# Residual trunk alternating recurrent mixing and windowed attention, each with a squared-ReLU MLP

A Trainium2 kernel in Tile, and a series of changes to it. Each change is traced through the code, then its result is given.

The kernel walks `depth` layers over a 1024 by 1024 residual stream; even layers call `rec_mix`, odd layers call `attention`, and each is followed by `out_proj` and `mlp`. Operands are split into a high and a low `F32R` part, and the tensor engine sums the cross products in PSUM, while the scalar and vector engines evacuate, normalise and split again. In attention, `unit` handles four heads of one 128-query block: scores against two or three key blocks, a softmax with a sink column, transposes of the weights, and a product with values held as high and low halves. Tiles come from tagged pools (`x` and `y` with eight slots, `w1` with three, PSUM as `m0` and `m1` with two banks each and `aux` with four). Tile derives the semaphores from the tile accesses, and a tile waits for its slot until the earlier holder's readers are done.

## The inputs

The reference program's inputs, by name, type and shape:

~~~text
x: float32 [1, 1024, 1024]
norm_g: float32 [2, 4, 1024]
rec_w_in: float32 [1, 1024, 3584]
rec_conv_w: float32 [1, 4, 512]
rec_conv_b: float32 [1, 512]
rg_w_r: float32 [1, 2, 4, 128, 128]
rg_b_r: float32 [1, 2, 512]
rg_w_i: float32 [1, 2, 4, 128, 128]
rg_b_i: float32 [1, 2, 512]
rg_lambda: float32 [1, 2, 512]
hgrn_lb_logits: float32 [2, 1, 512]
hgrn_norm_g: float32 [1, 512]
rec_w_out: float32 [1, 1024, 1024]
att_w_qkv: float32 [1, 1024, 1536]
att_sinks: float32 [1, 16]
att_w_o: float32 [1, 1024, 1024]
mlp_w1: float32 [2, 1024, 4096]
mlp_w2: float32 [2, 4096, 1024]
~~~

## The kernel

This version passes the check below. Parts that the changes do not touch are left out, as marked.

~~~python
from contextlib import ExitStack, contextmanager
import concourse.bass as bass
import concourse.tile as tile
from concourse import mybir
from concourse.masks import make_identity
from concourse._compat import with_exitstack
F32 = mybir.dt.float32
F32R = mybir.dt.float32r
BF16 = mybir.dt.bfloat16
U32 = mybir.dt.uint32
AF = mybir.ActivationFunctionType
ALU = mybir.AluOpType
AX = mybir.AxisListType
PSUM = bass.MemoryType.PSUM
DRAM = bass.MemoryType.DRAM
P = 128
D = 1024
S = 1024
KT = D // P
NB = S // P
DFF = 4 * D
EPS = 1e-6
DA = D // 2
DB = D // 2
HEADS = 4
HD = 64
NQ = 16
NKV = 4
GRP = NQ // NKV
TINY = 2.0 ** -60
ATT_ORDER = ("K00 Q010 Q000 K01 Q011 Q001 V00 !U00 !U01 !U02 V01 !U03 Q100 !U06 Q110 !U04 "
# ... lines 32 to 34 left out
REC_ORDER = ("X0 X1 L0 X2 A3 L1 X3 G0 L2 L3 V0 Q1 Q0 Z1 "
             "Z0 S0 z0 s0 z1 !O0 V1 S1 s1 Z3 Q2 G1 !O1 V2 "
             "Z2 G2 S2 z2 s2 !O2 z3 V3 Q3 S3 G3 s3 O3")
TABLES = {
# ... lines 39 to 46 left out
def trunk_kernel(ctx, tc, x, norm_g, rec_w_in, rec_conv_w, rec_conv_b, rg_w_r, rg_b_r, rg_w_i,
# ... lines 48 to 50 left out
    V, A, G, T, Y = nc.vector, nc.scalar, nc.gpsimd, nc.tensor, nc.sync
    cst = ctx.enter_context(tc.tile_pool(name="cst", bufs=1))
    xp = ctx.enter_context(tc.tile_pool(name="xp", bufs=8))
    yp = ctx.enter_context(tc.tile_pool(name="yp", bufs=8))
    wp = ctx.enter_context(tc.tile_pool(name="wp", bufs=2))
    dr = ctx.enter_context(tc.tile_pool(name="dr", bufs=1, space=DRAM))
    ident = cst.tile([P, P], F32, name="ident")
    make_identity(nc, ident)
    psum = ctx.enter_context(tc.tile_pool(name="psum", bufs=1, space=PSUM))
    mm_state = {"n": 0, "att": False}
    def mm_ps(tag="mm"):
        if tag == "mm":
            mm_state["n"] += 1
            tag = "m0" if mm_state["att"] else f"m{mm_state['n'] % 2}"
        elif tag == "s":
            tag = "m1"
        return psum.tile([P, 512], F32, tag=tag, name=tag, bufs=4 if tag == "aux" else 2)
    @contextmanager
    def phase(name, **kw):
        with tc.tile_pool(name=name, bufs=1, **kw) as pool:
            mm_state["att"] = name == "att"
            yield pool
    def split(hi, lo, src, eng=None):
        A.activation(hi, src, AF.Copy)
        (eng or V).tensor_tensor(lo, src, hi, op=ALU.subtract)
    def load_split(dram_view, shape, pool, tag, bufs):
        raw = wp.tile(shape, F32, tag="raw", name="raw")
        Y.dma_start(raw, dram_view)
        both = pool.tile(shape[:1] + [2] + shape[1:], F32R, tag=tag, name=tag + "hl", bufs=bufs)
        hi, lo = both[:, 0], both[:, 1]
        split(hi, lo, raw, G if mm_state.get('pool_lo') else None)
        return hi, lo
    ahead = {}
    def load_w1(w, c0):
        if (id(w.tensor), c0, w.offset) in ahead:
            return ahead.pop((id(w.tensor), c0, w.offset))
        return load_split(w[:, c0:c0 + P].rearrange("(k p) c -> p k c", p=P), [P, KT, P], wp, "w1", 3)
    def prefetch(jobs):
        for w, c0 in jobs:
            ahead[id(w.tensor), c0, w.offset] = load_w1(w, c0)
    def proj(xt, w, half, fine=False):
        xh, xl = xt
        wh, wl = w
# ... lines 94 to 102 left out
        return o
    def run_slabs(xt, jobs, fine=False):
        for hf in range(2):
            for w, evac in jobs:
                evac(hf, proj(xt, w, hf, fine))
    def rsqrt_mean(pool, ss, n, cnt, tag, act):
        def small(t):
            return pool.tile([P, n], F32, tag=tag + t, name=t, bufs=3)
        ms, y, e, r = (small(t) for t in "myer")
        V.tensor_scalar(ms, ss, 1.0 / cnt, EPS, op0=ALU.mult, op1=ALU.add)
        act(y, ms, AF.Ln)
        act(y, y, AF.Exp, scale=-0.5)
        V.tensor_tensor(e, y, y, op=ALU.mult)
        V.tensor_tensor(e, e, ms, op=ALU.mult)
        V.tensor_scalar(e, e, -0.5, 1.5, op0=ALU.mult, op1=ALU.add)
        V.tensor_tensor(r, y, e, op=ALU.mult)
        return r
    def rsqrt_neg2(pool, src, tag, junk=None):
        def small(t):
            return pool.tile([P, 1], F32, tag=tag + t, name=t, bufs=3)
        if junk is None:
            junk = pool.tile([P, D], BF16, tag="junk", name="junk", bufs=1)
        ss, ms, sq, y, e, r = (small(t) for t in "amsyer")
        A.activation(junk, src, AF.Square, accum_out=ss)
        V.tensor_scalar(ms, ss, 1.0 / D, EPS, op0=ALU.mult, op1=ALU.add)
        mm_state["sqrt"] = A.activation(sq, ms, AF.Sqrt)
# ... lines 129 to 132 left out
    def x_tile(name, dt=F32R):
        return xp.tile([P, 4, 512], dt, tag="x", name=name)
    class Acts:
        def __init__(self, strassen):
            self.strassen = strassen
            self.h, self.l, self.f = ([[None, None], [None, None]] for _ in range(3))
        def __iter__(self):
            return iter((self.h, self.l))
        def blocks(self, sh):
            for i in range(2):
                if not (self.strassen and sh):
                    self.h[i][sh], self.l[i][sh] = x_tile(f"xh{i}{sh}"), x_tile(f"xl{i}{sh}")
                if self.strassen:
                    self.f[i][sh] = x_tile(f"xf{i}{sh}", F32)
    def load_g(pool, layer, j):
        g = pool.tile([P, D], F32, tag="g", name="g", bufs=2)
        Y.dma_start(g, norm_g[layer, j, :].partition_broadcast(P))
        V.tensor_scalar(g, g, -0.5, None, op0=ALU.mult)
        return g
    def normed(pool, hb, g, hg):
        r = rsqrt_neg2(pool, hb, "rp", hg)
        V.scalar_tensor_tensor(hg, hb, r[:, 0:1], g, op0=ALU.mult, op1=ALU.mult)
    def turned(hg, i):
        pt = mm_ps("aux")
        for k in range(4):
            T.transpose(pt[:, k * P:(k + 1) * P], hg[:, (4 * i + k) * P:(4 * i + k + 1) * P], ident)
        return pt.rearrange("p (k c) -> p k c", k=4)
    def block_cols(b):
        return slice((b % 4) * P, (b % 4) * P + P)
    def prep(hg, xt, b):
        sh, blk = b // 4, block_cols(b)
        if b % 4 == 0:
            xt.blocks(sh)
        for i in range(2):
            p4 = turned(hg, i)
            hi, lo = xt.h[i][sh][:, :, blk], xt.l[i][sh][:, :, blk]
            A.activation(hi, p4, AF.Copy)
            V.tensor_tensor(lo, p4, hi, op=ALU.subtract)
            if xt.strassen:
                A.activation(xt.f[i][sh][:, :, blk], p4, AF.Copy)
    def g2_block(b, hids, ws, evac):
        n3 = 3 * len(hids)
        for c in range(2):
            o = mm_ps()
            n = 0
            for (hh, hl), (wh, wl) in zip(hids, ws):
                for p_, q_ in ((hh, wh), (hh, wl), (hl, wh)):
                    T.matmul(o, p_[:, b * P:(b + 1) * P], q_[:, c * 512:(c + 1) * 512],
                             start=(n == 0), stop=(n == n3 - 1))
                    n += 1
            ins = evac(slice(c * 512, (c + 1) * 512), o)
        return ins
    def make_tail(pool, acc, h_src, h_dst, layer, j_post, nxt, nbuf, mb):
        g_post = load_g(pool, layer, j_post)
        state = {}
        if nxt is not None:
            state["g"] = load_g(pool, *nxt)
            state["xt"] = Acts(nxt[1] == 2)
        def add_norm(b, after):
            m = acc[b]
            hb = pool.tile([P, D], F32, tag="hb", name="hb", bufs=nbuf)
            Y.dma_start(hb, h_src[b * P:(b + 1) * P, :])
            mg = pool.tile([P, D], F32, tag="mg", name="mg", bufs=mb)
# ... lines 196 to 198 left out
            if after is not None and nxt is None:
                tc.add_manual_dep(ins.ins, after.ins.name,
                                  mybir.DependencyInfo(mybir.DependencyClass.NoSync, mybir.DependencyReason.DATA),
                                  reason="evacuate the next block first")
            Y.dma_start(h_dst[b * P:(b + 1) * P, :], hb)
            if nxt is not None:
                normed(pool, hb, state["g"], m)
        def turn(b):
            if nxt is not None:
                prep(acc[b], state["xt"], b)
        return add_norm, turn, state
    def out_proj(ys, w, h_src, h_dst, layer, nxt, pre):
        hid = {}
        def two(k):
            t = xp.tile([P, 2, S], F32R, tag="x", name=f"hx{k}")
            hid[k] = (t[:, 0, :], t[:, 1, :])
            split(*hid[k], ys[k])
        def load_wo(k, pool, tag, bufs):
            return load_split(w[k * P:(k + 1) * P, :], [P, D], pool, tag, bufs)
        def copy(sl, o):
            return A.activation(acc[b][:, sl], o, AF.Copy)
        def add(sl, o):
            return V.tensor_tensor(acc[b][:, sl], o, acc[b][:, sl], op=ALU.add)
        for k in range(4):
            two(k)
        acc = {b: yp.tile([P, D], F32, tag="y", name=f"acc{b}") for b in range(4, NB)}
        ws = [load_wo(k, wp, "w1", 3) for k in range(3)] + [load_wo(3, xp, "x", 8)]
        for b in range(4, NB):
            g2_block(b, [hid[k] for k in range(4)], ws, copy)
        with phase("op") as pool:
            for k in (4, 5):
                two(k)
            for k in (6, 7):
                hid[k] = tuple(pool.tile([P, S], F32R, tag="hid", name=f"hid{v}", bufs=4) for v in "hl")
                split(*hid[k], ys[k])
            ws += [load_wo(k, pool, "wo", 4) for k in range(4, KT)]
            acc.update({b: yp.tile([P, D], F32, tag="y", name=f"acc{b}") for b in range(4)})
            add_norm, turn, st = make_tail(pool, acc, h_src, h_dst, layer, 1, nxt, 3, 2)
            for b in range(NB):
                if b < 4:
                    ins = g2_block(b, [hid[k] for k in range(KT)], ws, copy)
                else:
                    ins = g2_block(b, [hid[k] for k in range(4, KT)], ws[4:], add)
                if b >= 1:
                    add_norm(b - 1, ins)
                if b == 3:
                    prefetch(pre)
                if b == 4:
                    turn(0)
                if 4 <= b < 7:
                    turn(b - 3)
            add_norm(NB - 1, None)
        return st["xt"], acc
    n_pair = DFF // (2 * P)
    chunk_pairs = [range(1, 5), range(5, 8), range(8, 11), range(11, 14)]
    first_pair, last_pairs = 0, (14, 15)
    hid_d = {2 * p + e: dr.tile([P, S], F32, name=f"hid{2 * p + e}") for p in (first_pair, *last_pairs) for e in range(2)}
    hs_d = [{i: dr.tile([len(ps), P, 512], F32, name=f"hs{c}_{i}") for i in range(1, 8)}
            for c, ps in enumerate(chunk_pairs)]
    place = {p: (c, p - ps[0]) for c, ps in enumerate(chunk_pairs) for p in ps}
    def mlp(xt, hgs, layer, h_src, h_dst, nxt, pre):
        w1, w2 = mlp_w1[layer], mlp_w2[layer]
        f32 = lambda t: t.bitcast(F32)
        def strassen_in(pool):
            raws, ops, sums = {}, {}, {}
            def load(p):
                if p < 2:
                    t = pool.tile([P, KT, 2 * P], F32, tag="x" + "hl"[p] + "_7", name="raw2")
                else:
                    t = xp.tile([P, KT, 2 * P], F32, tag="x", name="raw2")
                Y.dma_start(t, w1[:, 2 * p * P:2 * (p + 1) * P].rearrange("(k p) c -> p k c", p=P))
                raws[p] = [t[:, :, 0:P], t[:, :, P:2 * P]]
            def put(p, i, hl):
                ops[p, i] = hl
            def pre_a(p):
                wh, wl = load_w1(w1, 2 * p * P)
                put(p, 1, (wh[:, 0:4], wl[:, 0:4]))
                put(p, 2, (wh[:, 4:8], wl[:, 4:8]))
            def quarters(p):
                r1, r2 = raws[p]
                return r1[:, 0:4], r1[:, 4:8], r2[:, 0:4], r2[:, 4:8]
            def sums1(p):
                a11, a12, a21, a22 = quarters(p)
                t = wp.tile([P, 2, 4, P], F32, tag="raw", name="s12")
                sums[p, 5], sums[p, 6] = t[:, 0], t[:, 1]
                V.tensor_tensor(t[:, 0], a21, a22, op=ALU.add)
                V.tensor_tensor(t[:, 1], t[:, 0], a11, op=ALU.subtract)
            def sums2(p):
                a11, a12, a21, a22 = quarters(p)
                t = wp.tile([P, 4, P], F32, tag="raw", name="s4")
                sums[p, 3] = t
                V.tensor_tensor(t, a12, sums[p, 6], op=ALU.subtract)
                V.tensor_tensor(a21, a11, a21, op=ALU.subtract)
            def lead_sums(p):
                a11, a12, a21, a22 = quarters(p)
                t = wp.tile([P, 4, P], F32, tag="raw", name="s1")
                sums[p, 5], sums[p, 6], sums[p, 3] = t, a11, a12
                V.tensor_tensor(t, a21, a22, op=ALU.add)
                V.tensor_tensor(a21, a11, a21, op=ALU.subtract)
                V.tensor_tensor(a11, t, a11, op=ALU.subtract)
                V.tensor_tensor(a12, a12, a11, op=ALU.subtract)
            def half(p, e, i, j):
                t = wp.tile([P, 2, KT, P], F32R, tag="w1", name="w1hl", bufs=3)
                h, l = t[:, 0], t[:, 1]
                split(h, l, raws[p][e])
                put(p, i, (h[:, 0:4], l[:, 0:4]))
                put(p, j, (h[:, 4:8], l[:, 4:8]))
            def sum_op(p, i):
                t = pool.tile([P, 2, 4, P], F32R, tag="ws", name="ws", bufs=3)
                split(t[:, 0], t[:, 1], sums.pop((p, i)))
                put(p, i, (t[:, 0], t[:, 1]))
            def prep_step(p, slot):
                if p >= n_pair:
                    return
                if slot == 2:
                    sums1(p)
                elif slot == 3:
                    sums2(p)
                    if p >= lead:
                        half(p, 0, 1, 2)
                elif slot == 4:
                    sum_op(p, 6)
                elif slot == 5:
                    half(p, 1, 7, 4)
                elif slot == 6:
                    sum_op(p, 5)
                    sum_op(p, 3)
            acts = {1: (xt.h[0][0], xt.l[0][0]), 2: (xt.h[1][0], xt.l[1][0])}
            def act_tiles(i):
                acts[i] = tuple(pool.tile([P, 4, 512], F32R, tag=f"x{v}_{i}", name=f"x{v}_{i}") for v in "hl")
            b11, b21 = xt.f[0][0], xt.f[1][0]
            def turn_far(b):
                blk = block_cols(b)
                h3, l3 = (t[:, :, blk] for t in acts[3])
                p4 = turned(hgs[b], 0)
                V.tensor_tensor(t1[:, :, blk], p4, b11[:, :, blk], op=ALU.subtract)
                p4 = turned(hgs[b], 1)
                A.activation(h3, p4, AF.Copy)
                V.tensor_tensor(l3, p4, h3, op=ALU.subtract)
                V.tensor_tensor(t2[:, :, blk], p4, t1[:, :, blk], op=ALU.subtract)
            def product(o, p, i, first, last):
                (ah, al), (bh, bl) = ops.pop((p, i)), acts[i]
                n = 0
                for k in range(4):
                    for a, b in ((ah, bh), (ah, bl), (al, bh)):
                        T.matmul(o, a[:, k, :], b[:, k, :], start=(first and n == 0), stop=(n == 11),
                                 skip_group_check=not first)
                        n += 1
            banks, temps, outs = {}, {}, {}
            half_s = (slice(0, 512), slice(512, 1024))
            def relu2(p, h, s, src):
                c = outs[p][h][:, half_s[s]]
                A.activation(c, c if src is None else src, AF.Relu)
                A.activation(c, c, AF.Square)
            def p1(p):
                banks[p, "a"] = mm_ps("aux")
                product(banks[p, "a"], p, 1, True, False)
                t = temps[p] = yp.tile([P, S], F32, tag="y", name="u")
                A.activation(t[:, half_s[0]], banks[p, "a"], AF.Copy)
            def p2(p):
                product(banks[p, "a"], p, 2, False, True)
                outs[p] = [yp.tile([P, S], F32, tag="y", name="hid0")]
                relu2(p, 0, 0, banks.pop((p, "a")))
            def store(p):
                t = temps[p]
                u2, u3 = t[:, half_s[0]], t[:, half_s[1]]
                c = lambda h, s: outs[p][h][:, half_s[s]]
                if p not in place:
                    for h in (1, 0):
                        Y.dma_start(hid_d[2 * p + h], outs[p][h])
# ... lines 369 to 371 left out
                s1, s2, s4 = u2, u3, yp.tile([P, 512], F32, tag="y", name="s4")
# ... lines 373 to 378 left out
            def side_by_side(p, i):
                t = temps[p]
                u2, u3 = t[:, half_s[0]], t[:, half_s[1]]
                c = lambda h, s: outs[p][h][:, half_s[s]]
                o = banks[p] if i == 4 else mm_ps({3: "m1", 5: "m0", 6: "aux", 7: "m1"}[i])
                banks[p] = o
                product(o, p, i, i != 4, True)
                if i == 3:
                    A.activation(c(0, 1), o, AF.Copy)
                elif i == 5:
                    outs[p].append(yp.tile([P, S], F32, tag="y", name="hid1"))
# ... lines 390 to 403 left out
            def rest(p, slot):
# ... lines 405 to 407 left out
                if slot == 1:
                    banks[p, "b"] = mm_ps("aux")
                    product(banks[p, "b"], p, 6, True, True)
                    V.tensor_tensor(u2, banks.pop((p, "b")), u2, op=ALU.add)
                elif slot == 3:
                    banks[p, "c"] = mm_ps("m0")
                    product(banks[p, "c"], p, 7, True, False)
                    V.tensor_tensor(u3, banks[p, "c"], u2, op=ALU.add)
                elif slot == 4:
                    banks[p, "d"] = mm_ps("m1")
                    product(banks[p, "d"], p, 5, True, False)
                    outs[p].append(yp.tile([P, S], F32, tag="y", name="hid1"))
                    V.tensor_tensor(c(1, 1), banks[p, "d"], u3, op=ALU.add)
                elif slot == 5:
                    product(banks[p, "c"], p, 4, False, True)
                    V.tensor_tensor(c(1, 0), banks.pop((p, "c")), u2, op=ALU.add)
                    relu2(p, 1, 1, None)
                elif slot == 6:
                    product(banks[p, "d"], p, 3, False, True)
                    V.tensor_tensor(c(0, 1), banks.pop((p, "d")), u2, op=ALU.add)
                    relu2(p, 1, 0, None)
                    relu2(p, 0, 1, None)
                    store(p)
            lead, both = 3, (0, 1)
            for p in range(lead):
                pre_a(p)
            for p in both:
# ... lines 435 to 499 left out
            def evac(sl, o):
                dst = acc[b][:, sl]
                if first:
                    return A.activation(dst, o, AF.Copy)
                return V.tensor_tensor(dst, o, dst, op=ALU.add)
# ... lines 505 to 515 left out
        def split_in_place(h, l):
            A.activation(h, f32(l), AF.Copy)
            V.tensor_tensor(l, f32(l), h, op=ALU.subtract)
        def plain_hid(j, t):
            h, l = t[:, 0], t[:, 1]
            Y.dma_start(f32(l), hid_d[j])
            return h, l
        def plain_w2(j, t):
            raw = wp.tile([P, D], F32, tag="raw", name="raw")
            Y.dma_start(raw, w2[j * P:(j + 1) * P, :])
            split(t[:, 0], t[:, 1], raw)
            return t[:, 0], t[:, 1]
        def hl_tile(pool, tag, **kw):
            return pool.tile([P, 2, S], F32R, tag=tag, name=tag + "hl", **kw)
        ORDER = (1, 6, 2, 7, 5, 4, 3)
        def strassen_out(pool):
            qt = pool.tile([P, 4, 512], F32, tag="f", name="q", bufs=6)
            seq = [(c, i) for c in range(len(chunk_pairs)) for i in ORDER]
            src, ops = {}, {}
            def tile_n(where, tag, dt, name, n, **kw):
                return where.tile([P, 4, 512], dt, tag=tag, name=name, **kw)[:, 0:n]
# ... lines 537 to 590 left out
            def finish():
                for m in range(4):
                    q = qt[:, m, :]
                    V.tensor_tensor(acc[m][:, 512:1024], acc[m][:, 512:1024], q, op=ALU.add)
                for m in range(4):
                    t = acc[4 + m].rearrange("p (e c) -> p e c", e=2)
                    q = qt[:, m:m + 1, :].to_broadcast([P, 2, 512])
                    V.tensor_tensor(t, t, q, op=ALU.add)
# ... lines 599 to 601 left out
        with phase("mlp2", reuse_waits="tile") as pool:
# ... lines 603 to 610 left out
            acc += [yp.tile([P, D], F32, tag="y", name=f"acc{b}") for b in range(NB)]
# ... lines 612 to 616 left out
            def last_ops(j):
                hids[j] = plain_hid(j, hl_tile(pool, "f", bufs=6))
                split_in_place(*hids[j])
                i = js.index(j)
                tiles[j] = hids[j], plain_w2(j, hl_tile(wp, "w1", bufs=3) if i < 2 else hl_tile(pool, "f", bufs=6))
# ... lines 622 to 636 left out
    def rec_mix(xt, r):
        w_in = rec_w_in[r]
        ys = [yp.tile([P, S], F32, tag="y", name=f"y{i}") for i in range(KT)]
        with phase("rec") as pool:
            def small(name, n):
                return pool.tile([P, n], F32, name=name)
            def h512(name, bufs=1):
                return pool.tile([P, 512], F32, tag=name, name=name, bufs=bufs)
            def t4(name, bufs=1, shape=(P, S)):
                return pool.tile(list(shape), F32, tag=name, name=name, bufs=bufs)
# ... lines 647 to 700 left out
            for d in range(2):
                m = pool.tile([P, P], F32, name=f"msk{d}")
# ... lines 703 to 708 left out
            for d in range(2):
                for hf in range(2):
                    a_ = pool.tile([P, 4, P], F32, name=f"att{d}{hf}")
# ... lines 712 to 715 left out
            def link(ins):
                if chain:
                    tc.add_manual_dep(ins.ins, chain[-1].ins.name,
                                      mybir.DependencyInfo(mybir.DependencyClass.NoSync, mybir.DependencyReason.DATA),
                                      reason="activation table order")
                chain.append(ins)
            def tab(out_, in_, func, **kw):
                if TABLES[func] != now[0]:
                    now[0] = TABLES[func]
                    link(A.preload_act_table_set(now[0]))
                link(A.activation(out_, in_, func, **kw))
            halves = [slice(0, 512), slice(512, 1024)]
            def rg_lru(hb, xa):
                wg = pool.tile([P, 2, 2, P], F32, tag="wg", name="wg", bufs=1)
# ... lines 730 to 737 left out
                xh, xl = (pool.tile([P, S], F32R, tag=f"st{v}", name=f"xc{v}", bufs=1) for v in range(2))
                V.tensor_copy(xh, xc)
                V.tensor_tensor(xl, xc, xh, op=ALU.subtract)
                gh, gl = (pool.tile([P, 2, 2, P], F32R, tag=t, name=t, bufs=1) for t in ("kd", "kt"))
# ... lines 742 to 776 left out
            def hg_f(c, zps):
                sp, km = h512("sp", 4), h512("km", 4)
                tab(sp, zps, AF.Sigmoid)
                V.tensor_scalar(sp, sp, omlb[:, c:c + 1], lb[:, c:c + 1], op0=ALU.mult, op1=ALU.add)
                V.tensor_scalar(km, sp, -1.0, 1.0, op0=ALU.mult, op1=ALU.add)
                g2 = h512("g2", 4)
                V.tensor_scalar(g2, sp, 1.0 / TINY, 1.0, op0=ALU.mult, op1=ALU.min)
                V.tensor_scalar(sp, sp, TINY, None, op0=ALU.max)
                return sp, km, g2
            def hg_cum(d, sp, g2):
                tab(sp, sp, AF.Ln)
                tab(g2, g2, AF.Ln)
                for s in range(8):
                    u = slice(s * 64, s * 64 + 64)
                    a_, b_ = sp[:, u], g2[:, u]
                    if d:
                        a_, b_ = a_[:, ::-1], b_[:, ::-1]
                    V.tensor_tensor_scan(a_, a_, b_, initial=0.0, op0=ALU.add, op1=ALU.add)
            def hg_dir(d, hf, cc, km, g2, q, v_n, qs, s_all):
# ... lines 796 to 810 left out
                lk = pool.tile([P, 2, 4, 64], F32, tag="lk", name="lk", bufs=1)
# ... lines 812 to 823 left out
                dec = pool.tile([P, 4], F32, tag="dec", name="dec", bufs=4)
# ... lines 825 to 860 left out
            def do_q(hd):
                q = qs_[hd] = t4("q", 2)
                def evac(hf, o):
                    A.activation(q[:, halves[hf]], o, AF.Copy)
                run_slabs(xt, [(load_w1(w_in, col(0, hd)), evac)])
            def do_v(hd):
                v_n = vs_[hd] = t4("v_n", 1, (P, NB, P))
                def evac(hf, o):
                    vt = h512("vt", 2)
                    A.activation(vt, o, AF.Copy)
                    pv = mm_ps("aux")
                    for n in range(4):
                        T.transpose(pv[:, n * P:(n + 1) * P], vt[:, n * P:(n + 1) * P], ident)
                    A.activation(v_n[:, 4 * hf:4 * hf + 4, :], pv.rearrange("p (n c) -> p n c", n=4), AF.Copy)
                run_slabs(xt, [(load_w1(w_in, col(3, hd)), evac)])
            def stage1(hd, d):
                w = load_w1(w_in, col(1 + d, hd))
                hfs = (0, 1) if d == 0 else (1, 0)
                for hf in hfs:
                    fs[hd, d, hf] = hg_f(4 * d + hd, proj(xt, w, hf))
                for hf in hfs:
                    hg_cum(d, fs[hd, d, hf][0], fs[hd, d, hf][2])
            def stage2(hd, d):
                dirs[hd, d] = t4(f"qs{d}"), t4(f"st{d}", 1, (P, NB, P))
                for hf in ((0, 1) if d == 0 else (1, 0)):
                    hg_dir(d, hf, *fs.pop((hd, d, hf)), qs_[hd], vs_[hd], *dirs[hd, d])
            def o_final(hd):
                y, v_n = ys[HEADS + hd], vs_[hd]
                for hf in range(2):
# ... lines 890 to 892 left out
                    for n in range(4):
                        nb = 4 * hf + n
                        o = po[:, n * P:(n + 1) * P]
                        terms = [(both[:, n * P:(n + 1) * P], v_n[:, nb, :])]
                        for d in range(2):
                            qs, st = dirs[hd, d]
                            if nb != (0 if d == 0 else NB - 1):
                                terms.append((qs[:, nb * P:(nb + 1) * P], st[:, nb, :]))
                        for i, (a_, b_) in enumerate(terms):
                            T.matmul(o, a_, b_, start=(i == 0), stop=(i == len(terms) - 1))
                    sq = h512("kt")
                    A.activation(sq, po, AF.Square)
                    ss = pool.tile([P, 4], F32, tag="oss", name="oss", bufs=2)
                    V.tensor_reduce(ss, sq.rearrange("p (n c) -> p n c", n=4), op=ALU.add, axis=AX.X)
                    rr = rsqrt_mean(pool, ss, 4, P, "ro", tab)
                    V.tensor_tensor(sq.rearrange("p (n c) -> p n c", n=4), po.rearrange("p (n c) -> p n c", n=4),
                                    rr.rearrange("p (n o) -> p n o", o=1).to_broadcast([P, 4, P]), op=ALU.mult)
                    pt = mm_ps("aux")
                    for n in range(4):
                        T.transpose(pt[:, n * P:(n + 1) * P], sq[:, n * P:(n + 1) * P], ident)
                    yh = y[:, halves[hf]]
                    V.scalar_tensor_tensor(yh, pt, ng[:, hd:hd + 1], yh, op0=ALU.mult, op1=ALU.mult)
            def gate_a(i):
                def evac(hf, o):
                    tab(ys[i][:, halves[hf]], o, AF.Gelu_apprx_tanh)
                return load_w1(w_in, DA + i * P), evac
            def gate_b(hd):
                def evac(hf, o):
                    yh = ys[HEADS + hd][:, halves[hf]]
                    tab(yh, o, AF.Sigmoid)
                    V.tensor_tensor(yh, o, yh, op=ALU.mult)
                run_slabs(xt, [(load_w1(w_in, col(4, hd)), evac)])
            def do_xa(hb):
                xa = t4("q", 2)
                def evac(hf, o):
                    A.activation(xa[:, halves[hf]], o, AF.Copy)
                run_slabs(xt, [(load_w1(w_in, hb * P), evac)])
                return xa
            run_slabs(xt, [gate_a(i) for i in range(3)], True)
            xas = {}
            steps = {
# ... lines 934 to 952 left out
    def attention(xt, a):
        w_qkv = att_w_qkv[a]
        ys = [yp.tile([P, S], F32, tag="y", name=f"y{i}") for i in range(KT)]
        with phase("att") as pool:
            cos, sin = pool.tile([P, S], F32, name="cos"), pool.tile([P, S], F32, name="sin")
            Y.dma_start(cos, cos_t)
            Y.dma_start(sin, sin_t)
            mask = pool.tile([P, 384], BF16, name="mask")
            V.memset(mask, 0.0)
            G.affine_select(out=mask, in_=mask, pattern=[[1, 384]], compare_op=ALU.is_ge, fill=-1e30,
                            base=0, channel_multiplier=-1)
            G.affine_select(out=mask, in_=mask, pattern=[[-1, 384]], compare_op=ALU.is_ge, fill=-1e30,
                            base=256, channel_multiplier=1)
            sink, nsink = pool.tile([P, NQ], F32, name="sink"), pool.tile([P, NQ], F32, name="nsink")
            Y.dma_start(sink, att_sinks[a].partition_broadcast(P))
            V.tensor_scalar(nsink, sink, -1.0, None, op0=ALU.mult)
            def h512(name, bufs=2):
                return pool.tile([P, 512], F32, tag=name, name=name, bufs=bufs)
            def slab(c0, put):
                def evac(hf, o):
                    sl = slice(hf * 512, hf * 512 + 512)
                    qf, rot = h512("qf"), h512("rot", 2)
                    A.activation(qf, o, AF.Copy)
                    for i, j in ((0, 1), (1, 0), (2, 3), (3, 2)):
                        Y.dma_start(rot[32 * i:32 * i + 32, :], qf[32 * j:32 * j + 32, :])
                    V.tensor_tensor(qf, qf, cos[:, sl], op=ALU.mult)
                    G.tensor_tensor(rot, rot, sin[:, sl], op=ALU.mult)
                    (G if mm_state.get('pool_lo') else V).tensor_tensor(qf, qf, rot, op=ALU.add)
                    put(hf, sl, qf)
                return load_w1(w_qkv, c0), evac
            lo64, hi64 = slice(0, 64), slice(64, 128)
            kh, kl, vs = {}, {}, {}
            def put_k(pair):
                def f(hf, sl, r):
                    for e in range(2):
                        g = 2 * pair + e
                        src, oth = (lo64, hi64) if e == 0 else (hi64, lo64)
                        A.activation(kh[g][src, sl], r[src, :], AF.Copy)
                        V.tensor_tensor(kl[g][src, sl], r[src, :], kh[g][src, sl], op=ALU.subtract)
                        Y.dma_start(kl[g][oth, sl].bitcast(F32), kl[g][src, sl].bitcast(F32))
                        Y.dma_start(kh[g][oth, sl].bitcast(F32), kh[g][src, sl].bitcast(F32))
                return f
            def t4r(name, bufs):
                return pool.tile([P, S], F32R, tag=name, name=name, bufs=bufs)
            def put_q(g, e0):
                def f(hf, sl, r):
                    for e in range(2):
                        src, oth = (lo64, hi64) if e == 0 else (hi64, lo64)
                        t = qst[g, hf, e0 + e]
                        A.activation(t[src, :], r[src, :], AF.Copy)
                        (G if g else V).tensor_tensor(t[oth, :], r[src, :], t[src, :], op=ALU.subtract)
                return f
            def do_v(pair):
                for e in range(2):
                    vs[2 * pair + e] = pool.tile([P, NB, P], F32R, tag="vs", name="vs", bufs=2)
                def evac(hf, o):
                    vt = h512("qf")
                    A.activation(vt, o, AF.Copy)
                    pv = mm_ps("aux")
                    for n in range(4):
                        T.transpose(pv[:, n * P:(n + 1) * P], vt[:, n * P:(n + 1) * P], ident)
                    pv4 = pv.rearrange("p (n e c) -> p n e c", n=4, e=2)
                    for e in range(2):
                        t = vs[2 * pair + e][:, 4 * hf:4 * hf + 4, :]
                        A.activation(t[:, :, 0:64], pv4[:, :, e, :], AF.Copy)
                        V.tensor_tensor(t[:, :, 64:128], pv4[:, :, e, :], t[:, :, 0:64], op=ALU.subtract)
                return load_w1(w_qkv, (NQ + NKV) * HD + pair * P), evac
            qst = {}
            def new_qst(g, hf):
                for j in range(GRP):
                    qst[g, hf, j] = pool.tile([P, 512], F32R, tag="qst", name="qst", bufs=8)
            def new_kv(pair):
                for e in range(2):
                    kh[2 * pair + e] = t4r("kh", 2)
                    kl[2 * pair + e] = t4r("kl", 2)
            def k_job(pair):
                return slab(NQ * HD + pair * P, put_k(pair))
            def unit(g, n):
                lo, hi = max(n - 1, 0), min(n + 2, NB)
                nk = hi - lo
                mo = (lo - n + 1) * P
                qo = (n % 4) * P
                nm = pool.tile([P, GRP], F32, tag="nm", name="nm", bufs=2)
                sm = pool.tile([P, GRP, 3 * P + 1], F32, tag="sm", name="sm", bufs=2)
                heads = slice(g * GRP, (g + 1) * GRP)
                G.tensor_copy(sm[:, :, 0:1], nsink[:, heads].rearrange("p (j o) -> p j o", o=1))
                for j in range(GRP):
                    o = mm_ps("s")[:, 0:nk * P]
                    q = qst[g, n // 4, j][:, qo:qo + P]
                    T.matmul(o, q, kh[g][:, lo * P:hi * P], start=True, stop=False)
                    T.matmul(o, q, kl[g][:, lo * P:hi * P], start=False, stop=True)
                    V.tensor_tensor_reduce(out=sm[:, j, 1:1 + nk * P], in0=o, in1=mask[:, mo:mo + nk * P], scale=-0.125,
                                           scalar=nsink[:, g * GRP + j:g * GRP + j + 1], op0=ALU.add, op1=ALU.min,
                                           accum_out=nm[:, j:j + 1])
                den = pool.tile([P, GRP], F32, tag="den", name="den", bufs=2)
                for j in range(GRP):
                    e_ = sm[:, j, 0:1 + nk * P]
                    A.activation(e_, e_, AF.Exp, scale=-1.0, bias=nm[:, j:j + 1], accum_out=den[:, j:j + 1])
                V.reciprocal(den, den)
                for j in range(GRP):
                    e_ = sm[:, j, 1:1 + nk * P]
                    V.tensor_scalar(e_, e_, den[:, j:j + 1], None, op0=ALU.mult)
                po = mm_ps("aux")
                for kc in range(nk):
                    pt = mm_ps("aux")
                    for j in range(GRP):
                        T.transpose(pt[:, j * P:(j + 1) * P], sm[:, j, 1 + kc * P:1 + (kc + 1) * P], ident)
                    ph = pool.tile([P, 512], F32R, tag="ph", name="ph", bufs=2)
                    pl = pool.tile([P, 512], F32R, tag="pl", name="pl", bufs=2)
                    split(ph, pl, pt)
                    a_ = vs[g][:, lo + kc, :]
                    T.matmul(po, a_, ph, start=(kc == 0), stop=False)
                    T.matmul(po, a_, pl, start=False, stop=(kc == nk - 1))
                ph_ = pool.tile([64, 512], F32, tag="po", name="posb", bufs=1)
                A.activation(ph_, po[64:128, :], AF.Copy)
                for j in range(GRP):
                    dst = ys[2 * g + j // 2][64 * (j % 2):64 * (j % 2) + 64, n * P:(n + 1) * P]
                    V.tensor_tensor(dst, po[0:64, j * P:(j + 1) * P], ph_[:, j * P:(j + 1) * P], op=ALU.add)
            jobs, seen = {}, 0
            def start_job(key):
                kind, i = key[0], int(key[1])
                if kind == "K":
                    new_kv(i)
                    return k_job(i)
                if kind == "V":
                    return do_v(i)
                s2 = int(key[2])
                return slab(i * GRP * HD + s2 * P, put_q(i, 2 * s2))
            for st in ATT_ORDER.split():
                if "U" in st:
                    g, n = int(st[-2]), int(st[-1])
                    mm_state["pool_lo"] = True
                    if st[0] == "!":
                        with tc.high_priority():
# ... lines 1087 to 1090 left out
                key, hf = st[:-1], int(st[-1])
                if key not in jobs:
                    jobs[key] = start_job(key)
                if key[0] == "Q" and (int(key[1]), hf, 0) not in qst:
                    new_qst(int(key[1]), hf)
                w, evac = jobs[key]
                seen += 1
                evac(hf, proj(xt, w, hf, seen <= 6))
            mm_state["pool_lo"] = False
        return ys
    depth = norm_g.shape[0]
    n_sub = 2 * depth
    hd_ = [x[0]] + [dr.tile([S, D], F32, name=f"hres{i}") for i in range(n_sub - 1)] + [out[0]]
    def first_slabs(layer):
        if layer >= depth:
            return []
        if layer % 2 == 0:
            return [(rec_w_in[layer // 2], DA + i * P) for i in range(3)]
        return [(att_w_qkv[layer // 2], c) for c in (NQ * HD, 0, P)]
    with phase("pre") as pool:
        A.preload_act_table(AF.Sqrt)
        xt = Acts(False)
        hbs = []
        def load_x(b):
            hbs.append(pool.tile([P, D], F32, tag="hb", name="hb", bufs=NB))
            Y.dma_start(hbs[b], x[0, b * P:(b + 1) * P, :])
# ... lines 1117 to 1120 left out
        for b in range(NB):
            hg = pool.tile([P, D], F32, tag="hg", name="hg", bufs=4)
            normed(pool, hbs[b], g0, hg)
            prep(hg, xt, b)
            prefetch(todo[b:b + 1])
            if b + 2 < NB:
                load_x(b + 2)
    for layer in range(depth):
        i = layer // 2
        if layer % 2 == 0:
            ys = rec_mix(xt, i)
            w_o = rec_w_out[i]
        else:
            ys = attention(xt, i)
            w_o = att_w_o[i]
        xt, hgs = out_proj(ys, w_o, hd_[2 * layer], hd_[2 * layer + 1], layer, (layer, 2),
                           [(mlp_w1[layer], 2 * j * P) for j in range(3)])
        nxt = (layer + 1, 0) if layer + 1 < depth else None
        xt = mlp(xt, hgs, layer, hd_[2 * layer + 1], hd_[2 * layer + 2], nxt, first_slabs(layer + 1))
_INS = ['x', 'norm_g', 'rec_w_in', 'rec_conv_w', 'rec_conv_b', 'rg_w_r', 'rg_b_r', 'rg_w_i', 'rg_b_i',
        'rg_lambda', 'hgrn_lb_logits', 'hgrn_norm_g', 'rec_w_out', 'att_w_qkv', 'att_sinks', 'att_w_o',
        'mlp_w1', 'mlp_w2']
_OUTS = [((1, 1024, 1024), 'float32')]
def _rope_tables(np):
    half = HD // 2
    pos = np.arange(S, dtype=np.float32)
    inv = np.float32(10000.0) ** (-np.arange(0, HD, 2, dtype=np.float32) / np.float32(HD))
    ang = pos[None, :] * inv.astype(np.float32)[:, None]
    c, s = np.cos(ang).astype(np.float32), np.sin(ang).astype(np.float32)
    cos = np.concatenate([c, c, c, c], axis=0)
    sin = np.concatenate([-s, s, -s, s], axis=0)
    return np.ascontiguousarray(cos), np.ascontiguousarray(sin)
def kernel(**inputs):
# ... lines 1154 to 1157 left out
    from concourse.bass_utils import run_bass_kernel_spmd as _run
    nc = _bacc.Bacc("TRN2", target_bir_lowering=False, num_devices=1)
    arrays, args = {}, []
    cos, sin = _rope_tables(_np)
    feeds = [(n, _np.ascontiguousarray(inputs[n])) for n in _INS] + [("cos", cos), ("sin", sin)]
    for name, a in feeds:
        arrays[f"in_{name}_dram"] = a
        args.append(nc.dram_tensor(f"in_{name}_dram", a.shape, _mybir.dt.from_np(a.dtype), kind="ExternalInput").ap())
    for i, (shape, dtype) in enumerate(_OUTS):
        dt = _mybir.dt.from_np(_np.dtype(dtype))
        args.append(nc.dram_tensor(f"out_{i}_dram", shape, dt, kind="ExternalOutput").ap())
# ... lines 1169 to 1173 left out
~~~

## The check

Each version is built for the chip and then run in the instruction-level simulator with its race detector on. The run must end, and the outputs must be finite and agree with the reference within bounds. A version can fail by a data race (a PSUM bank conflict among them), a semaphore race, a deadlock, NaN or inf, wrong values, a read of memory that it has not written, or a refusal by the build. The simulator fills memory that was never written with NaN and refuses most reads of bytes that still belong to an earlier tile. Tile gives a tile its slot at its first write; tiles of one tag take their slots in the order in which the code first writes them, while other ready work may be reordered; a deadlock over slots is found when the kernel is built.

## Change 1, to the kernel above

~~~diff
--- before.py
+++ after.py
@@ -1037,10 +1037,15 @@
                 heads = slice(g * GRP, (g + 1) * GRP)
                 G.tensor_copy(sm[:, :, 0:1], nsink[:, heads].rearrange("p (j o) -> p j o", o=1))
                 for j in range(GRP):
-                    o = mm_ps("s")[:, 0:nk * P]
-                    q = qst[g, n // 4, j][:, qo:qo + P]
-                    T.matmul(o, q, kh[g][:, lo * P:hi * P], start=True, stop=False)
-                    T.matmul(o, q, kl[g][:, lo * P:hi * P], start=False, stop=True)
+                    if j % 2 == 0:
+                        pair = [mm_ps("s")[:, 0:nk * P] for _ in range(2)]
+                        q2 = [qst[g, n // 4, j + e][:, qo:qo + P] for e in range(2)]
+                        kv = slice(lo * P, hi * P)
+                        for e in range(2):
+                            T.matmul(pair[e], q2[e], kh[g][:, kv], start=True, stop=False)
+                        for e, rows in enumerate((lo64, hi64)):
+                            T.matmul(pair[e], q2[e][rows, :], kl[g][rows, kv], start=False, stop=True)
+                    o = pair[j % 2]
                     V.tensor_tensor_reduce(out=sm[:, j, 1:1 + nk * P], in0=o, in1=mask[:, mo:mo + nk * P], scale=-0.125,
                                            scalar=nsink[:, g * GRP + j:g * GRP + j + 1], op0=ALU.add, op1=ALU.min,
                                            accum_out=nm[:, j:j + 1])
@@ -1049,9 +1054,6 @@
                     e_ = sm[:, j, 0:1 + nk * P]
                     A.activation(e_, e_, AF.Exp, scale=-1.0, bias=nm[:, j:j + 1], accum_out=den[:, j:j + 1])
                 V.reciprocal(den, den)
-                for j in range(GRP):
-                    e_ = sm[:, j, 1:1 + nk * P]
-                    V.tensor_scalar(e_, e_, den[:, j:j + 1], None, op0=ALU.mult)
                 po = mm_ps("aux")
                 for kc in range(nk):
                     pt = mm_ps("aux")
@@ -1063,11 +1065,15 @@
                     a_ = vs[g][:, lo + kc, :]
                     T.matmul(po, a_, ph, start=(kc == 0), stop=False)
                     T.matmul(po, a_, pl, start=False, stop=(kc == nk - 1))
+                rd = mm_ps("aux")
+                for j in range(GRP):
+                    T.transpose(rd[0:64, j * P:(j + 1) * P], den[:, j:j + 1].to_broadcast([P, 64]), ident)
                 ph_ = pool.tile([64, 512], F32, tag="po", name="posb", bufs=1)
                 A.activation(ph_, po[64:128, :], AF.Copy)
+                V.tensor_tensor(ph_, po[0:64, :], ph_, op=ALU.add)
                 for j in range(GRP):
                     dst = ys[2 * g + j // 2][64 * (j % 2):64 * (j % 2) + 64, n * P:(n + 1) * P]
-                    V.tensor_tensor(dst, po[0:64, j * P:(j + 1) * P], ph_[:, j * P:(j + 1) * P], op=ALU.add)
+                    V.tensor_tensor(dst, rd[0:64, j * P:(j + 1) * P], ph_[:, j * P:(j + 1) * P], op=ALU.mult)
             jobs, seen = {}, 0
             def start_job(key):
                 kind, i = key[0], int(key[1])
~~~

It computes attention scores two heads at a time, limits the `kl` product to one half of the rows, and moves the division by `den` from the weights to the output through transposes into `rd`. Two things are to be checked: whether the rows chosen for `kl` hold the high part `put_q` wrote, and whether each output column is scaled once by its own query's reciprocal.

`put_q` chooses rows by parity: `src` is `lo64` for `e == 0` and `hi64` for `e == 1`. The copy into `t[src, :]` is the high part, and the subtraction puts the remainder in `t[oth, :]`. Here `e0` is `2 * s2` and a pair starts at even `j`, so `pair[e]` is a head of parity `e`, and `enumerate((lo64, hi64))` names its high rows. `put_k` fills both halves of `kl` and `kh`, so only remainder times `kl` is dropped. The two half-height matmuls use different `m1` banks, and each bank sees one row half beside the full-height product.

The transposes put query q of head `j` at column `j * P + q` of `pt`, hence of `po`. `rd` holds `den[q, j]`, already inverted by `V.reciprocal(den, den)`, at that column. The `tensor_scalar` loop is gone, so the closing `ALU.mult` is the only scaling. For `nk` of 3, `aux` is first written as `pt`, `po`, `pt`, `pt`, `rd`; the first `pt` is free once `split` has read it, so `rd` finds a slot.

Verdict: it passes the check.

Result: the version passed the check.

## Change 2, on top of change 1

~~~diff
--- before.py
+++ after.py
@@ -1041,10 +1041,10 @@
                         pair = [mm_ps("s")[:, 0:nk * P] for _ in range(2)]
                         q2 = [qst[g, n // 4, j + e][:, qo:qo + P] for e in range(2)]
                         kv = slice(lo * P, hi * P)
-                        for e in range(2):
-                            T.matmul(pair[e], q2[e], kh[g][:, kv], start=True, stop=False)
-                        for e, rows in enumerate((lo64, hi64)):
-                            T.matmul(pair[e], q2[e][rows, :], kl[g][rows, kv], start=False, stop=True)
+                        for i, (k_, swap) in enumerate(((kh, 0), (kh, 1), (kl, 0))):
+                            for e in range(2):
+                                rows = (lo64, hi64)[e ^ swap]
+                                T.matmul(pair[e], q2[e][rows, :], k_[g][rows, kv], start=(i == 0), stop=(i == 2))
                     o = pair[j % 2]
                     V.tensor_tensor_reduce(out=sm[:, j, 1:1 + nk * P], in0=o, in1=mask[:, mo:mo + nk * P], scale=-0.125,
                                            scalar=nsink[:, g * GRP + j:g * GRP + j + 1], op0=ALU.add, op1=ALU.min,
~~~

It replaces the full-height `kh` matmul by two half-height ones per head and interleaves the row halves of both heads in `pair`. Two things are to be checked: whether the three matmuls into each `pair[e]` add every needed product of query and key parts exactly once, and whether matmuls from different row halves into one `pair[e]` bank are kept from overlapping.

By `put_q`, an even head keeps its high part in `lo64` and its remainder in `hi64`; an odd head has them reversed. For `pair[0]` the three passes read `kh` on `lo64`, `kh` on `hi64` and `kl` on `lo64`; for `pair[1]` the halves swap. That is high by `kh`, remainder by `kh`, high by `kl`, bracketed by `start=(i == 0)` and `stop=(i == 2)`. Each product enters once.

Every score matmul now contracts 64 partitions starting at 0 or 64, so two row tiles are in use. Pass `i = 0` writes `pair[0]` from rows 0-63 and pass `i = 1` writes it from rows 64-127. Only one matmul stands between them, into `pair[1]` and also on rows 64-127.

The Trainium skill, "TensorE: Matmul & The Clock Gate", has different row groups run concurrently, starting about 4 ns apart. Its page "PSUM — Partial Sum Buffer" leaves ordering two row tiles on one bank to software. Operand waits concern writers of `qst` and `kh`, not the first matmul. Both write 256 or 384 columns of one bank unordered: a race, on a chip too.

Verdict: it fails with a data race.

Result: the version failed with a data race.

~~~text
PsumBankConflict: PSUM bank conflict (core 0): PE WRITE(m1_10133) and the earlier PE WRITE(m1_10133) both use PSUM bank 4, partitions 0-31, and nothing orders them: the earlier instruction is PE instruction #5612 and engine PE is only synchronized with PE instructions through #5596. PSUM collision: two Tensor Engine matmuls from different row tiles (stationary operands at SBUF partitions 0 and 64, tiling mode 64x128) write the same PSUM bank quadrant (partitions 0-127 and 0-127) without ordering. The PE array runs different row tiles of one tiling mode concurrently; on trn2 this is NRT error 1004 (PSUM_COLLISION) at 4 or more fp32 columns per matmul and silently wrong sums at 1-2 columns. Order the two with a semaphore wait, or put them on different banks. (neuron-cc's scheduler fences such pairs, in a pass concourse does not run; Tile serializes the accesses to each PSUM bank.)
[cut]
~~~

## Change 3, on top of change 1

~~~diff
--- before.py
+++ after.py
@@ -1065,15 +1065,11 @@
                     a_ = vs[g][:, lo + kc, :]
                     T.matmul(po, a_, ph, start=(kc == 0), stop=False)
                     T.matmul(po, a_, pl, start=False, stop=(kc == nk - 1))
-                rd = mm_ps("aux")
-                for j in range(GRP):
-                    T.transpose(rd[0:64, j * P:(j + 1) * P], den[:, j:j + 1].to_broadcast([P, 64]), ident)
                 ph_ = pool.tile([64, 512], F32, tag="po", name="posb", bufs=1)
                 A.activation(ph_, po[64:128, :], AF.Copy)
-                V.tensor_tensor(ph_, po[0:64, :], ph_, op=ALU.add)
                 for j in range(GRP):
                     dst = ys[2 * g + j // 2][64 * (j % 2):64 * (j % 2) + 64, n * P:(n + 1) * P]
-                    V.tensor_tensor(dst, rd[0:64, j * P:(j + 1) * P], ph_[:, j * P:(j + 1) * P], op=ALU.mult)
+                    V.tensor_tensor(dst, po[0:64, j * P:(j + 1) * P], ph_[:, j * P:(j + 1) * P], op=ALU.add)
             jobs, seen = {}, 0
             def start_job(key):
                 kind, i = key[0], int(key[1])
@@ -1140,7 +1136,7 @@
             ys = attention(xt, i)
             w_o = att_w_o[i]
         xt, hgs = out_proj(ys, w_o, hd_[2 * layer], hd_[2 * layer + 1], layer, (layer, 2),
-                           [(mlp_w1[layer], 2 * j * P) for j in range(3)])
+                           [(mlp_w1[layer], 2 * j * P) for j in range(2)])
         nxt = (layer + 1, 0) if layer + 1 < depth else None
         xt = mlp(xt, hgs, layer, hd_[2 * layer + 1], hd_[2 * layer + 2], nxt, first_slabs(layer + 1))
 _INS = ['x', 'norm_g', 'rec_w_in', 'rec_conv_w', 'rec_conv_b', 'rg_w_r', 'rg_b_r', 'rg_w_i', 'rg_b_i',
~~~

It removes the `rd` transposes and the multiply by them, adding the two halves of `po` straight into `ys`, and prefetches two `mlp_w1` slabs instead of three. Two things are to be checked: whether `pre_a` obtains the third slab and its `w1` slot without the prefetch, and whether every attention output written to `ys` has been divided by its softmax denominator.

`out_proj` calls `prefetch(pre)` after `g2_block` at `b == 3`, the last block that reads `ws[0]` to `ws[2]`, so all three `w1` slots come free there. Two go to columns 0 and 256. `pre_a(2)` asks `load_w1` for column 512, finds no such key in `ahead`, and falls through to `load_split`, which reads the same slab into a `w1` tile. Three tiles meet three slots; the slab only arrives later.

In the version it starts from, `sm` after `AF.Exp` holds `exp(score - max)` and is transposed as it is, so `po` gathers the unnormalised sum of weights times values. `den` gets the weight sum with the sink column, and `V.reciprocal(den, den)` inverts it. The reader of that reciprocal was the transpose into `rd`, which the diff deletes.

`den` is local to `unit`, and after `V.reciprocal` it is now read nowhere in that function. The last line adds `po[0:64]` to `ph_` and stores the sum. With up to 257 unmasked keys and the sink, each output is too large by its own denominator, a factor particular to query and head.

Verdict: it gives wrong values.

Result: the version gave wrong values.

~~~text
output 0 (1, 1024, 1024): relative error 2.273e-01 (under 2e-2 is asked for); farthest at (0, 120, 236): -1.6500108242034912 for 1.1915903091430664
~~~

## Change 4, to the kernel above

~~~diff
--- before.py
+++ after.py
@@ -1032,42 +1032,49 @@
                 nk = hi - lo
                 mo = (lo - n + 1) * P
                 qo = (n % 4) * P
-                nm = pool.tile([P, GRP], F32, tag="nm", name="nm", bufs=2)
-                sm = pool.tile([P, GRP, 3 * P + 1], F32, tag="sm", name="sm", bufs=2)
-                heads = slice(g * GRP, (g + 1) * GRP)
-                G.tensor_copy(sm[:, :, 0:1], nsink[:, heads].rearrange("p (j o) -> p j o", o=1))
+                mx = pool.tile([P, GRP], F32, tag="mx", name="mx", bufs=2)
+                sm = []
                 for j in range(GRP):
                     o = mm_ps("s")[:, 0:nk * P]
                     q = qst[g, n // 4, j][:, qo:qo + P]
                     T.matmul(o, q, kh[g][:, lo * P:hi * P], start=True, stop=False)
                     T.matmul(o, q, kl[g][:, lo * P:hi * P], start=False, stop=True)
-                    V.tensor_tensor_reduce(out=sm[:, j, 1:1 + nk * P], in0=o, in1=mask[:, mo:mo + nk * P], scale=-0.125,
-                                           scalar=nsink[:, g * GRP + j:g * GRP + j + 1], op0=ALU.add, op1=ALU.min,
-                                           accum_out=nm[:, j:j + 1])
+                    s_ = pool.tile([P, nk * P], F32, tag="sm", name="sm", bufs=8)
+                    V.tensor_tensor_reduce(out=s_, in0=o, in1=mask[:, mo:mo + nk * P], scale=1.0, scalar=-1e30,
+                                           op0=ALU.add, op1=ALU.max, accum_out=mx[:, j:j + 1])
+                    sm.append(s_)
+                nm = pool.tile([P, GRP], F32, tag="nm", name="nm", bufs=2)
+                V.scalar_tensor_tensor(nm, mx, -0.125, nsink[:, g * GRP:(g + 1) * GRP], op0=ALU.mult, op1=ALU.min)
+                es = pool.tile([P, GRP], F32, tag="es", name="es", bufs=1)
+                V.tensor_tensor(es, sink[:, g * GRP:(g + 1) * GRP], nm, op=ALU.add)
+                A.activation(es, es, AF.Exp)
                 den = pool.tile([P, GRP], F32, tag="den", name="den", bufs=2)
                 for j in range(GRP):
-                    e_ = sm[:, j, 0:1 + nk * P]
-                    A.activation(e_, e_, AF.Exp, scale=-1.0, bias=nm[:, j:j + 1], accum_out=den[:, j:j + 1])
+                    A.activation(sm[j], sm[j], AF.Exp, scale=0.125, bias=nm[:, j:j + 1], accum_out=den[:, j:j + 1])
+                V.tensor_tensor(den, den, es, op=ALU.add)
                 V.reciprocal(den, den)
                 for j in range(GRP):
-                    e_ = sm[:, j, 1:1 + nk * P]
-                    V.tensor_scalar(e_, e_, den[:, j:j + 1], None, op0=ALU.mult)
+                    V.tensor_scalar(sm[j], sm[j], den[:, j:j + 1], None, op0=ALU.mult)
                 po = mm_ps("aux")
                 for kc in range(nk):
                     pt = mm_ps("aux")
                     for j in range(GRP):
-                        T.transpose(pt[:, j * P:(j + 1) * P], sm[:, j, 1 + kc * P:1 + (kc + 1) * P], ident)
+                        T.transpose(pt[:, j * P:(j + 1) * P], sm[j][:, kc * P:(kc + 1) * P], ident)
                     ph = pool.tile([P, 512], F32R, tag="ph", name="ph", bufs=2)
                     pl = pool.tile([P, 512], F32R, tag="pl", name="pl", bufs=2)
                     split(ph, pl, pt)
                     a_ = vs[g][:, lo + kc, :]
                     T.matmul(po, a_, ph, start=(kc == 0), stop=False)
                     T.matmul(po, a_, pl, start=False, stop=(kc == nk - 1))
+                rd = mm_ps("aux")
+                for j in range(GRP):
+                    T.transpose(rd[0:64, j * P:(j + 1) * P], den[:, j:j + 1].to_broadcast([P, 64]), ident)
                 ph_ = pool.tile([64, 512], F32, tag="po", name="posb", bufs=1)
                 A.activation(ph_, po[64:128, :], AF.Copy)
+                V.tensor_tensor(ph_, po[0:64, :], ph_, op=ALU.add)
                 for j in range(GRP):
                     dst = ys[2 * g + j // 2][64 * (j % 2):64 * (j % 2) + 64, n * P:(n + 1) * P]
-                    V.tensor_tensor(dst, po[0:64, j * P:(j + 1) * P], ph_[:, j * P:(j + 1) * P], op=ALU.add)
+                    V.tensor_tensor(dst, rd[0:64, j * P:(j + 1) * P], ph_[:, j * P:(j + 1) * P], op=ALU.mult)
             jobs, seen = {}, 0
             def start_job(key):
                 kind, i = key[0], int(key[1])
~~~

It keeps scores in one `sm` tile per head, computes the sink term separately in `es`, and adds a multiply of the output by transposed reciprocals in `rd`. Two things are to be checked: whether `nm`, `es` and `den` together give the softmax denominator with the sink counted once, and whether each output is multiplied by the reciprocal in `den` exactly once.

`mx` receives the maximum of `o` plus `mask`, and `nm` is the minimum of `-0.125 * mx` and `nsink`, which is minus the larger of scaled score and sink. `es` is `exp(sink + nm)`. Each `A.activation(sm[j], sm[j], AF.Exp, scale=0.125, ...)` sums only keys into `den[:, j:j + 1]`, since `sm[j]` has no sink column, and `V.tensor_tensor(den, den, es, op=ALU.add)` adds the sink once. The denominator is right.

`V.reciprocal(den, den)` then overwrites `den` with its inverse, and two places read it. The first is `V.tensor_scalar(sm[j], sm[j], den[:, j:j + 1], None, op0=ALU.mult)`, the scaling of the weights, which the diff rewrites for `sm[j]` but does not remove. The weights transposed into `pt` are therefore already normalised, and `po` already holds the finished output in its two halves.

The second is the transpose of `den[:, j:j + 1]` into `rd`, which puts the same inverse at column `j * P + q`. The closing `ALU.mult` multiplies the summed halves by it. What reaches `ys` is the weighted sum over the denominator squared, so every query whose denominator exceeds 1 comes out too small by that denominator.

Verdict: it gives wrong values.

Result: the version gave wrong values.

~~~text
output 0 (1, 1024, 1024): relative error 4.195e-01 (under 2e-2 is asked for); farthest at (0, 415, 345): 1.9841549396514893 for -2.4259402751922607
~~~
